# A change to a kernel

A Trainium2 kernel in raw Bass. Each change is traced through the code before it is run; then its result is given, and at the end why.

## The inputs

From the reference program:

~~~python
D_MODEL = 1024
BATCH = 1
SEQ = 256
DEPTH = 1
GRID_W = 64
CTX_LEN = 256
N_MIXERS = 2
MIXER_DELTA = 0
MIXER_HYENA = 1
N_DELTA_LAYERS = (DEPTH - MIXER_DELTA + N_MIXERS - 1) // N_MIXERS
N_HYENA_LAYERS = (DEPTH - MIXER_HYENA + N_MIXERS - 1) // N_MIXERS
EPS = 1e-6
DN_HEAD_DIM = 128
DN_HEADS = D_MODEL // DN_HEAD_DIM
DN_INNER = DN_HEADS * DN_HEAD_DIM
DN_CONV = 5
DN_CHUNK = 64
DN_CHUNK_LOG2 = 6
DN_PROJ = 4 * DN_INNER + 4 * DN_HEADS
HY_WIDTH = D_MODEL
HY_SHORT = 3
HY_BANDS = 16
HY_EMB = 1 + 2 * HY_BANDS
HY_FF = 64
HY_FAST = 0.3
HY_SLOW = 1.5
HY_TARGET = 1e-2
PEER_HEADS = 8
PEER_NKEYS = 128
PEER_EXPERTS = PEER_NKEYS * PEER_NKEYS
PEER_DK = 256
PEER_TOPK = 16
PEER_BLOCK = 128
DEPTH_2 = 2
D_MIX = D_MODEL
SSD_WIDTH = D_MIX // 2
SSD_HEAD_DIM = 64
SSD_HEADS = SSD_WIDTH // SSD_HEAD_DIM
SSD_GROUPS = 2
SSD_STATE = 64
SSD_CONV = 4
SSD_CONV_DIM = SSD_WIDTH + 2 * SSD_GROUPS * SSD_STATE
SSD_CHUNK = 128
DT_MIN = 0.001
DT_MAX = 0.1
HGRN_WIDTH = D_MIX // 4
def setup_inputs(seed=0):
    out = dict(first_inputs(seed))
    for name, value in second_inputs(seed + 1).items():
        if name != "x":
            out[name + "_2"] = value
    return out
def setup_inputs(seed=0):
    import zlib
    import numpy as np
    out = dict(_drawn_inputs(seed))
    spreads = {}
    factors = {'norm_g': 3.61,
     'dn_norm_g': 5.266,
     'norm_mix_g_2': 3.36,
     'norm_ffn_g_2': 3.298,
     'final_norm_g_2': 2.896,
     'conv_b_2': 6.155,
     'ssd_d_2': 2.807,
     'ssd_norm_g_2': 5.566,
     'hgrn_lower_bounds_2': 6.656,
     'hgrn_norm_g_2': 8.0,
     'b_grp_2': 6.705,
     'b_exp_2': 5.292}
    for name, (base, spread) in spreads.items():
        noise = np.random.default_rng([zlib.crc32(name.encode()), seed]).standard_normal(out[name].shape)
        drawn = base * np.exp(spread * noise) if base else spread * noise
        out[name] = jnp.asarray(drawn.astype(out[name].dtype))
    for name, factor in factors.items():
        out[name] = (out[name] * factor).astype(out[name].dtype)
    return out
~~~

## The kernel

This version passes the check below. Parts that the changes do not touch are left out, as marked.

~~~python
from contextlib import ExitStack
import numpy as np
import concourse.bass as bass
from concourse import mybir
F32 = mybir.dt.float32
U32 = mybir.dt.uint32
F32R = mybir.dt.float32r
ALU = mybir.AluOpType
ACT = mybir.ActivationFunctionType
AX = mybir.AxisListType.X
P = 128
T = 256
NT = T // P
D = 1024
KC = D // P
EPS = 1e-6
CW = 512
SLOT = KC * CW
NRING = 3
DN_H = 8
DN_BLOCK = 64
ROWS, ROW_W = 4, 64
# ... lines 23 to 28 stand in the diff
GATE_FLOOR = 1e-30
NGRP, EPG, NEXP, FE = 4, 8, 32, 256
LEVELS = 7
TRI = P * 3
NEG = -3.0e38
def shape_constants():
    i = np.arange(P)
    row, col = i[:, None], i[None, :]
    parts = {}
    parts["ident"] = row == col
# ... lines 39 to 77 left out
    out, at = [], {}
    n = 0
    for k, v in parts.items():
        at[k] = (n, v.shape[1])
# ... lines 82 to 85 left out
class Steps:
    def __init__(self, sem, names, base=0, done=None):
        self.sem, self.names, self.at = sem, names, {n: base + i + 1 for i, n in enumerate(names)}
# ... lines 89 to 96 left out
    def wait(self, eng, name):
        eng.wait_ge(self.sem, self.at[name])
class Chain:
    def __init__(self, eng, sem):
        self.eng, self.sem, self.n = eng, sem, 0
# ... lines 102 to 105 left out
def bc(ap, axis, n):
    v = ap.unsqueeze(axis)
    shape = list(v.shape)
    shape[axis] = n
    return v.broadcast_to(shape)
def build(nc, io):
    ctx = ExitStack()
    with ctx:
        def sb(name, shape, dt=F32):
            return ctx.enter_context(nc.sbuf_tensor(name, shape, dt))
        def sem(name):
            return ctx.enter_context(nc.semaphore(name))
        WORDS = NRING * SLOT + 32768 + 3 * P + 2 * NT * D + D + 3 * T + 256 + 1536
        slab_at = (nc.sbuf_base + 31) // 32 * 32
        ring = sb("ring", [P, WORDS])
        RB = NRING * SLOT
# ... lines 122 to 127 left out
        def r32(word, *shape):
            over.append(nc.alloc_sbuf_tensor_at(f"over{len(over)}", [P, *shape], F32R, offset=slab_at + 4 * word))
            v = over[-1][tuple(slice(None) for _ in range(len(shape) + 1))]
            return v, v.bitcast(F32)
        cst = fixed(3 * P)
        ident, ones, iota = cst[:, 0:P], cst[:, P:2 * P], cst[:, 2 * P:3 * P]
        X_at = taken[0]
        X = fixed(NT * D).rearrange("p (t d) -> p t d", t=NT)
        hT_at = taken[0]
        hT = fixed(KC * T).rearrange("p (k t) -> p k t", k=KC)
        GT_at = taken[0]
        GT = fixed(D)
        idx = fixed(3 * T).rearrange("p (a t) -> p a t", a=3)
        sm = fixed(256)
        spare_at = taken[0]
        PS = ctx.enter_context(nc.psum_tensor("PS", [P, 8, 512], F32))
        def arena(off, *shape):
            n = int(np.prod(shape))
            v = ring[:, RB + off:RB + off + n]
            if len(shape) == 1:
                return v
            names = "abcd"[:len(shape)]
            return v.rearrange(f"p ({' '.join(names)}) -> p {' '.join(names)}",
                               **{names[i]: shape[i] for i in range(1, len(shape))})
        MOD = arena(26624, 6, D)
# ... lines 153 to 164 left out
        stream = []
# ... lines 166 to 169 left out
        def ring_load(src):
            n = len(free_at)
            free_at.append(None)
            def load(sp):
# ... lines 174 to 179 left out
                sp.dma_start(dst, src).then_inc(s_ring[n % NRING], 16)
# ... lines 181 to 191 left out
        def exact3(out, lhs, rhs, start, stop):
            nc.tensor.matmul(out, lhs[0], rhs[0], start=start, stop=False)
            nc.tensor.matmul(out, lhs[0], rhs[1], start=False, stop=False)
            return nc.tensor.matmul(out, lhs[1], rhs[0], start=False, stop=stop)
        NOW, LATER = 4, 8 + 12 * LAYERS
        GRP = 4
        CHUNK = GRP * CW
        silu_c = sm[:, 184:184 + 3 * KC].rearrange("p (a k) -> p a k", a=3)
        mod_row = nc.dram_tensor("mod_row", (LATER, CW), F32).ap()
# ... lines 201 to 204 left out
        def chunk_src(w, g, k):
            return w[GRP * g:GRP * g + GRP, :, k * CW:(k + 1) * CW].rearrange("n p c -> p n c")
        def chunk_view(words):
            return words.rearrange("p (n c) -> p n c", n=GRP)
        def mod_chunk(bank, chunk, k, cond):
            for j in range(GRP):
                ins = nc.tensor.matmul(PS[32 * j:32 * j + 32, bank, :], cond, chunk[:, j, :], start=k == 0, stop=False,
                                       tile_position=(0, 32 * j))
            return ins
        def mod_bias(bank, bias):
            for j in range(GRP):
                ins = nc.tensor.matmul(PS[32 * j:32 * j + 32, bank, :], ones[0:1, 0:32], bias[:, j, :], start=False, stop=True,
                                       tile_position=(0, 32 * j))
            return ins
        def load_mod_now(sp, layer, part):
            lo, hi = ((0, 2), (2, 6))[part]
            src = mod_row[8 + 12 * layer + 2 * lo:8 + 12 * layer + 2 * hi].rearrange("n c -> (n c)").unsqueeze(0)
            sp.dma_start(MOD[:, lo:hi, :].rearrange("p a b -> p (a b)"),
                         src.broadcast_to([P, (hi - lo) * D])).then_inc(s_mod[1 + 2 * layer + part], 16)
# ... lines 224 to 226 left out
        def load_gain(g_dram):
            gain_loads.append(g_dram)
            n = len(gain_loads)
            def pool(e, c):
                e.dma_start(GT, g_dram.unsqueeze(0).broadcast_to([P, D])).then_inc(s_gain, 16)
# ... lines 232 to 311 left out
                dv_s.mark(nc.vector.scalar_tensor_tensor(A, cols[:, :, 1, :], 1.0, bc(gcol, 1, 2), ALU.add, ALU.mult), "A")
# ... lines 313 to 319 left out
                def part(k):
                    e.wait_ge(s_chunk[k], 16)
                    mod_chunk(0, chunks[k], k, rep[:, k, :])
# ... lines 323 to 354 left out
        def out_norm_stage(tag, rows, rT, first, gain, tmp, pool, mods, sc, sh, dest, A, sq, HN, split=None, logits=None, early=None):
# ... lines 356 to 650 left out
        sq = hT.rearrange("p k t -> p (k t)").rearrange("p (a c) -> p a c", a=4)
# ... lines 652 to 661 left out
        V, K = ([(w, t, b) for b in range(2) for t in range(NQ)] for w in "vk")
# ... lines 663 to 710 left out
            def row(g):
                dn2_pe.wait(e, ("c", KC * g + KC - 1))
                dn2_ac.mark(A.copy(c_row[:, g, :], PS[:, 3 + g, :]), ("row", g))
# ... lines 714 to 777 left out
            c(D_.tensor_copy(Gc, tr_bank("G")[:, 0:64].rearrange("p (t c) -> p t c", t=NQ)))
            c(D_.tensor_copy(Gtot, tr_bank("G")[:, 64:128].rearrange("p (t c) -> p t c", t=NQ)))
# ... lines 780 to 805 left out
            def sums(g):
                if g:
                    dn2_ac.wait(e, ("rt", g - 1))
                for j in range(4):
                    i = 4 * g + j
                    dn2_ac.wait(e, ("sq", i))
                    dn2_pe.mark(nc.tensor.matmul(PS[32 * j:32 * j + 32, 0, :], ones[:, 0:32], sq[:, j, :], start=True, stop=True,
                                                 tile_position=(0, 32 * j)), ("ss", i))
# ... lines 814 to 819 left out
                    dn2_pe.mark(nc.tensor.matmul(PS[:, 1 + i % 2, :], pick, rn[:, i // 4 % 2, :], start=True, stop=True), ("bc", i))
# ... lines 821 to 855 left out
                    nc.tensor.matmul(tr_bank("G")[:, o:o + 8], MASK[m], g16[:, t, d * 8:d * 8 + 8], start=True, stop=True)
                ins = nc.tensor.matmul(tr_bank("G")[:, 64 + t * 16:80 + t * 16], ones, g16[:, t, :], start=True, stop=True)
# ... lines 858 to 873 left out
        HB = DN_BLOCK
# ... lines 875 to 881 left out
        buf = []
# ... lines 883 to 1196 left out
        def dl_dve_prog(e, c):
# ... lines 1198 to 1228 left out
            def q_decay(gi):
                for d in range(2):
                    dl_ac[d].wait(e, (gi, "eG"))
                    g, tk = buf[d][f"qg{gi % 2}"], slice(tile(d, gi) * P, tile(d, gi) * P + P)
# ... lines 1233 to 1263 left out
            def update(gi):
# ... lines 1265 to 1268 left out
                for d in range(2):
                    s = state[:, d, heads(gi), :]
                    dl_pe[d].wait(e, (gi, "ds"))
                    dl_dv[d].wait(e, (gi, "sg"))
                    dl_dv[d].mark(V.tensor_tensor(s, s, wide(d, "ds"), ALU.add), (gi, "s"))
# ... lines 1274 to 1365 left out
        def pool_delta(e, c):
            blank = ring[:, spare_at + 5 * P:spare_at + 5 * P + CW]
            c(nc.gpsimd.memset(blank, 0.0))
            for home in y_homes:
                e.dma_start(home.rearrange("(p a) (b d) -> p (a b) d", p=P, d=CW),
                            blank.unsqueeze(1).broadcast_to([P, 4 * D // CW, CW])).then_inc(s_blank, 16)
            e.dma_start(mod_row[GRP:2 * GRP, :], c_row[0:P:32, 1, :]).then_inc(s_crow, 16)
            e.wait_ge(s_crow, 32)
            e.dma_start(MOD[:, 2:6, :].rearrange("p a b -> p (a b)"),
                        mod_row[0:2 * GRP].rearrange("n c -> (n c)").unsqueeze(0).broadcast_to([P, 4 * D])).then_inc(s_mod[0], 16)
            e.dma_start(ngb, io["dn_ng"].unsqueeze(0).broadcast_to([P, P])).then_inc(s_ng, 16)
# ... lines 1377 to 1379 left out
        def delta_read(sp):
            for d in range(2):
                dl_pe[d].wait(sp, dl_pe[d].names[-1])
        stream.append(delta_read)
# ... lines 1384 to 1396 stand in the diff
            def load(sp):
                for n in range(lo, hi):
                    g, k = n // KC, n % KC
                    if n >= LBUF:
                        pq_pe.wait(sp, ("l", n - LBUF))
                    sp.dma_start(l_buf[n % LBUF], chunk_src(io["mod_w"], 2 + g, k)).then_inc(s_lw[n % LBUF], 16)
                    if k == LBUF:
                        sp.dma_start(l_bias[g % 2].rearrange("p n c -> p (n c)"),
                                     io["mod_b"][8 + GRP * g:8 + GRP * g + GRP].rearrange("n c -> (n c)").unsqueeze(0)
# ... lines 1406 to 1409 left out
        stream.append(lambda sp: dno_pe.wait(sp, ("mm", 1, 1)))
# ... lines 1411 to 1413 left out
        NPH = 2 * PH
# ... lines 1415 to 1425 left out
        triple, found = arena(15360, PICKS), arena(15616, PICKS).bitcast(U32)
        third, word = [arena(12928 + i * PICKS, 2 * NT, PH // 2 * TOPK) for i in range(2)]
        shift = arena(12928 + 2 * PICKS, 2 * NT, PH // 2 * TOPK).bitcast(U32)
        three = arena(12928 + 3 * PICKS, 2, NT, PH // 2, NW)
        TS = arena(15872, NT, PH, TOPK)
        pos = arena(16128, NT, PH, TOPK)
# ... lines 1432 to 1437 stand in the diff
        score_units = [(i, t) for i, (lo, hi) in enumerate(BATCH) for t in ((None,) if hi - lo == 2 else range(NT))]
        ss_names = [("s", i, t) for i, t in score_units]
        tr_names = [("tr", a) for a in range(3)]
        L_AT, NSB = 5, 3
        l_bank = [3, 7, 6] + [4, 5, 6]
        def after_q(n):
            return [x for x in ss_names if BATCH[x[1]][1] == n] if n < NPH else []
        pq_pe = steps("pe", [x for n in range(NPH) for x in [("q", n)] + after_q(n) + ([("l", n - L_AT)] if n >= L_AT else [])] +
                      ss_names[-NT:] + [("l", m) for m in range(NPH - L_AT, NG0 * KC)] + tr_names)
# ... lines 1447 to 1456 left out
        def pool_pq(e, c):
# ... lines 1458 to 1462 left out
            for q in range(2):
                e.wait_ge(s_lrow[q], 16 * ((NG0 + 1 - q) // 2))
        def row_out(e, g):
            e.dma_start(mod_row[8 + GRP * g:8 + GRP * g + GRP, :],
                        ring[0:P:32, spare_at + g % 2 * CW:spare_at + (g % 2 + 1) * CW]).then_inc(s_lrow[g % 2], 16)
# ... lines 1468 to 1471 left out
        def pe_pq(e, c):
            def scores(names):
                e.wait_ge(s_pk, 16)
                for x in names:
# ... lines 1476 to 1480 left out
                    at = 0
# ... lines 1482 to 1487 left out
            def vectors(m):
                g, k = m // KC, m % KC
                e.wait_ge(s_lw[m % LBUF], 16 * (m // LBUF + 1))
# ... lines 1491 to 1511 left out
            pq_dv.wait(e, "sel")
# ... lines 1513 to 1517 left out
        def act_pq(e, c):
            def scores(names):
                for x in names:
                    pq_pe.wait(e, x)
                    pq_ac.mark(nc.scalar.copy(*unit_view(x[1], x[2], PS[:, 4 + ss_names.index(x) % NSB, :])), x)
            pq_ac.mark(nc.scalar.copy(GT, MOD[:, 5, :]), "gt")
            for n in range(NPH):
                pq_pe.wait(e, ("q", n))
# ... lines 1526 to 1528 left out
            for g in range(NG0):
                pq_pe.wait(e, ("l", KC * g + KC - 1))
# ... lines 1531 to 1534 left out
        def dve_pq(e, c):
# ... lines 1536 to 1579 left out
            def pick(h0):
                hs = slice(h0, h0 + HH)
                picked = partf[:, :, :, hs, :].rearrange("p a t h k -> p (a t) (h k)")
                at = [(three[:, a, t], U1h[:, t, hs, a, :]) for a in range(2) for t in range(NT)]
# ... lines 1584 to 1611 left out
            g = sel[:, 2].rearrange("p t (h k) -> p t h k", h=PH)
            for t in range(NT):
                ins = V.tensor_tensor(g[:, t], TS[:, t], TS[:, t, :, 0:1].broadcast_to([P, PH, TOPK]), ALU.subtract)
            pq_dv.mark(ins, "max")
            pq_ac.wait(e, "exp")
            g16v = sel[:, 2].rearrange("p t (h k) -> p (t h) k", h=PH)
# ... lines 1618 to 1664 stand in the diff
            equal(0)
            for n in range(NGR):
# ... lines 1667 to 1677 stand in the diff
                e.wait_ge(s_scaled_a, n + 1)
                if n >= 4:
                    e.wait_ge(s_gev, n - 3)
                for q in range(GQ):
                    ins = nc.tensor.matmul(PS[:, n % 4, q * NK:(q + 1) * NK], hot[:, n % NHOT, 0, q, :],
                                           hot[:, n % NHOT, 1, q, :], start=True, stop=True)
# ... lines 1684 to 1691 stand in the diff
                    w_pe.mark(ins, ("l", m))
            e.wait_ge(s_gmm, NGR)
            return w_pe
        def act_g(e, c):
            def scale(n):
# ... lines 1697 to 1703 stand in the diff
            for n in range(NGR):
                if n + 2 < NGR:
                    scale(n + 2)
                e.wait_ge(s_gmm, n + 1)
                nc.scalar.copy(G[:, :, n * GQ:n * GQ + GQ],
                               PS[:, n % 4, :].rearrange("p (q j) -> p j q", q=GQ)).then_inc(s_gev, 1)
                for m in w_at.get(n, ()):
# ... lines 1711 to 1867 stand in the diff
            two = final is not None and mix is not None
            A, HN = arena(12288 + D, D), arena(12288 + 4 * D, NT, D)
            ss1 = [[("ss", t, 0), ("half", t), ("ss", t, 1), ("rt", t)] for t in range(NT)]
            ss2 = [[("ss2", t), ("rt2", t)] if two else [] for t in range(NT)]
# ... lines 1872 to 1878 left out
            def cols(s):
# ... lines 1880 to 1882 left out
            def act(e, c):
                A_ = nc.scalar
                def squares(t, s):
                    dv_s.wait(e, ("x", t, s))
                    ac_s.mark(A_.activation(sq2[:, cols(s)], X[:, t, cols(s)], ACT.Square,
                                            accum_out=sm[:, 2 * t + s:2 * t + s + 1]), ("ss", t, s))
# ... lines 1889 to 1894 left out
                def second_half(t):
                    squares(t, 1)
                    ac_s.mark(A_.activation(sm[:, 8 + t:9 + t], sm[:, 2 * t + 1:2 * t + 2], ACT.Sqrt, bias=sm[:, 4 + t:5 + t],
                                            scale=1.0 / D), ("rt", t))
# ... lines 1899 to 1907 left out
                def out(t):
                    if mix is not None:
                        pe_s.wait(e, ("hT", t, 1))
# ... lines 1911 to 1920 left out
            def dve(e, c):
# ... lines 1922 to 1945 left out
                def mix_norm(t):
                    ac_s.wait(e, ("rt2" if two else "rt", t))
                    at = 12 + t if two else 8 + t
# ... lines 1949 to 1951 left out
                def out(t):
                    pe_s.wait(e, ("hT", t, 0))
# ... lines 1954 to 2015 left out
            else:
                s_out = sem("s_store")
                def sp_store(sp):
                    for t in range(NT):
                        dv_s.wait(sp, ("n", t))
                        sp.dma_start(store[t], X[:, t, :]).then_inc(s_out, 16)
                    sp.wait_ge(s_out, 16 * NT)
                stage(tag, dve=dve, act=act)
                stream.append(sp_store)
            return dv_s
        gain_mix = arena(4096, D)
        wdt_raw = ring[:, spare_at:spare_at + 64]
# ... lines 2028 to 2034 stand in the diff
        NSEG = 3
        SEG = ((0, 0), (0, 1), (1, 1))
        for layer in range(LAYERS):
            L = f"l{layer}_"
            release_ring("peer_experts" if layer == 0 else "l0_experts")
            load_wdt(layer)
            first_in = len(free_at)
            for s in (0, 1, 6, 2, 3, 5, 7):
                w = io[f"w_in{layer}"][s]
                ring_load(w if s != 3 else w.rearrange("p (k c) -> p k c", c=CW)[:, :, 0:T])
# ... lines 2045 to 2050 stand in the diff
                tail_stage("peer_out", GT, 0, final=peer_gb, mix=mix, gb_mix=gain_mix, loaded=((s_fin, 16), (s_lin[0], 32)))
            else:
                tails.append(tail_stage("l0_moe_out", None, 20480, mix=mix, gb_mix=GT, loaded=((s_next[0], 16), (s_lin[1], 16))))
            mcn = ("lev_mask", "lev_sum", "cos", "sin", "ret_decay", "inc3", "swap")
# ... lines 2055 to 2080 left out
            def proj(L=L, layer=layer, first_in=first_in):
# ... lines 2082 to 2088 left out
                s_whi, s_wuse, s_xhi, s_xlo = (sem(L + n) for n in ("whi", "wuse", "phi", "plo"))
# ... lines 2090 to 2110 left out
                def pool(e, c):
                    def load(dst, src, s):
                        e.dma_start(dst, src).then_inc(s, 16)
                    def row(a, k):
                        return a.unsqueeze(0).broadcast_to([P, k])
# ... lines 2116 to 2125 left out
                def pe(e, c):
                    keep_clock(3, 7)
                    for p, groups in enumerate(SL):
                        if p >= 2:
                            ac_s.wait(e, SL[p - 2][-1])
                        for q in range(4):
                            u = 4 * p + q
                            if p == 0:
                                e.wait_ge(s_xlo, q + 1)
                            lo_s.wait(e, u)
                            w = whi[u % 3][0], wlo[u % 3]
                            for k2 in range(2):
                                k = 2 * q + k2
                                for g in groups:
# ... lines 2140 to 2145 left out
                                    else:
                                        tk = slice(g[2] * P, (g[2] + 1) * P)
# ... lines 2148 to 2174 left out
                def out_of_psum(e, p, g):
                    A = nc.scalar
                    pe_s.wait(e, g)
                    if g[0] == "T":
                        i = g[1]
                        src = PS[:, bank(p, g):bank(p, g) + 2, 0:T]
# ... lines 2181 to 2201 left out
                def act(e, c):
                    A = nc.scalar
                    for u in range(NU):
                        if u < 4:
                            A.copy(xhi[:, 2 * u:2 * u + 2, :], hT[:, 2 * u:2 * u + 2, :]).then_inc(s_xhi, 1)
# ... lines 2207 to 2234 left out
                def dve(e, c):
# ... lines 2236 to 2249 left out
                    for u in range(NU):
                        if u < 4:
                            e.wait_ge(s_xhi, u + 1)
                            V.tensor_tensor(xlo[:, 2 * u:2 * u + 2, :], hT[:, 2 * u:2 * u + 2, :], xhi32[:, 2 * u:2 * u + 2, :],
                                            ALU.subtract).then_inc(s_xlo, 1)
# ... lines 2255 to 2364 left out
                    def sums(b):
                        for a in range(4):
                            hp, ch = a // 2, a % 2
                            lf = logf[:, ch, hp * P:(hp + 1) * P]
                            if b == 0:
                                ins = nc.tensor.matmul(PS[:, 4 + a, :], lf, lev_sum[:, 0:4, :], start=True, stop=True)
                            else:
                                ac_s.wait(e, ("ex", 0, a))
                                nc.tensor.matmul(PS[:, 4 + a, 0:3 * P], lf, lev_sum[:, 4:7, :], start=True, stop=True)
                                ins = nc.tensor.matmul(PS[:, 4 + a, 3 * P:], lf, lev_sum[:, 7 + ch, :], start=True, stop=True)
                            pe_s.mark(ins, ("sum", b, a))
# ... lines 2376 to 2633 left out
            NXR, NRAW, CHW = 3, 16, SLOT // 2
            NOWHERE = 65536.0
            STAT = 0
            NTWO, NONE, NPAIR = 3, 7, 15
# ... lines 2638 to 2756 left out
            def experts(L=L, mo_pe=mo_pe, mo_ac=mo_ac, mo_dv=mo_dv, router_logits=router_logits, s_rt=s_rt, chunk_at=chunk_at,
# ... lines 2758 to 2945 left out
                def pe(e, c):
                    T_ = nc.tensor
                    def landed(r, kind):
                        n = chunk_no[r, kind]
                        q = (n + FIRST_RAW) % NRAW
                        e.wait_ge(s_raw[q], chunk_at[n])
                        return raws[q]
                    def strips(ranks):
                        w = P // len(ranks)
                        return [(r, slice(q * w, q * w + w), (0, q * w) if q or w < P else None) for q, r in enumerate(ranks)]
                    def gate_up_part(kind, ranks, bank, x, ks=range(KC)):
                        w = {r: landed(r, kind).rearrange("p (k f) -> p k f", k=KC) for r in ranks}
                        half = slice(0, FE) if kind == "A" else slice(FE, 2 * FE)
                        for k in ks:
                            for r, cols, at in strips(ranks):
                                ins = T_.matmul(PS[cols, bank, half], x[:, k, cols], w[r][:, k, :], start=k == 0, stop=k == KC - 1,
                                                tile_position=at)
# ... lines 2963 to 2982 left out
                    def turn(i):
# ... lines 2984 to 3042 left out
                def pool(e, c):
                    def column(b, f):
                        return bass.IndirectOffsetOnAxis(ap=where[:, f * NBLK + b:f * NBLK + b + 1], axis=0)
                    def gather(i):
                        if i >= NXR:
                            mo_pe.wait(e, ("X", i - NXR))
                        e.indirect_dma_start(out=xr[i % NXR], out_offset=None, in_=x_rows, in_offset=column(blocks[i][0], 1),
                                             bounds_check=T - 1, oob_is_err=False).then_inc(s_xg[i % NXR], 16)
                    def scatter(i):
                        mo_dv.wait(e, ("y", i))
                        e.indirect_dma_start(out=y_rows, out_offset=column(blocks[i][0], 0), in_=yb[i % 2], in_offset=None,
                                             bounds_check=2 * T - 1, oob_is_err=False).then_inc(s_sc[i % 2], 16)
                    e.dma_start(x_rows.rearrange("(t p) d -> p t d", p=P), HN).then_inc(s_xrow, 16)
# ... lines 3056 to 3107 left out
def layout(i):
# ... lines 3109 to 3112 left out
    a["mod_w"] = np.concatenate([ada[4:]] + [slots(i["w_ada_2"][l]) for l in range(LAYERS)])
    a["mod_b"] = np.concatenate([i["ada_b"][0][4 * CW:]] + [i["b_ada_2"][l] for l in range(LAYERS)]).reshape(-1, CW)
# ... lines 3115 to 3118 left out
    a["dn_wba"] = np.ascontiguousarray(w[:, 4 * D:]).reshape(P, KC * 32)
    a["dn_cw"] = np.ascontiguousarray(i["dn_conv_w"][0].reshape(DN_TAPS, 24, P).transpose(2, 1, 0)).reshape(P, 24 * DN_TAPS)
    a["dn_alog"], a["dn_dt"] = i["dn_a_log"].reshape(16), i["dn_dt_bias"].reshape(16)
    a["dn_ng"] = i["dn_norm_g"][0]
# ... lines 3123 to 3130 stand in the diff
        cut = np.cumsum([512, 768, 8, 256, 256, 256, 256, 256, 256, 256, 256])[:-1]
        z, xbc, dt, hq, hf, hi, hg, rq, rk, rv, rg = np.split(w, cut, axis=1)
        def swap(m):
            return m.reshape(D, RE_H, 2, HD // 2)[:, :, ::-1].reshape(D, RE_H * HD)
        a[f"w_in{l}"] = slots(np.concatenate([xbc, hq, hf, rq, rk, swap(rq), swap(rk), hf, z, hi, hg, rv, rg], 1))
        a[f"w_dt{l}"] = np.ascontiguousarray(dt).reshape(P, KC * 8)
        a[f"ng_mix{l}"], a[f"ng_ffn{l}"] = i["norm_mix_g_2"][l], i["norm_ffn_g_2"][l]
        cw = np.concatenate([i["conv_w_2"][l], i["conv_b_2"][l][None]], 0)
        a[f"conv{l}"] = np.ascontiguousarray(cw.reshape(5, 6, P).transpose(2, 1, 0)).reshape(P, 30)
# ... lines 3140 to 3157 left out
    io = {k[3:]: nc.dram_tensor(k, v.shape, mybir.dt.from_np(v.dtype), kind="ExternalInput").ap()
          for k, v in arrays.items()}
# ... lines 3160 to 3163 left out
~~~

## The check

Each version is built for the chip and then run in the instruction-level simulator with its race detector on. The run must end, and the outputs must be finite and agree with the reference within bounds. A version can fail by a data race, a semaphore race, a deadlock, NaN or inf, wrong values, a read of memory that it has not written, or a refusal by the build. The simulator fills memory that was never written with NaN and refuses most reads of bytes that still belong to an earlier tile. The race detector takes semaphore waits and drains, with what follows from them, as order. Queue order serves between TensorE's matmuls and transposes, except in the row-tile case below; on another engine it does not order a compute instruction's write after an earlier compute instruction's read, whatever the distance. It also counts as data races, when nothing orders them, two engines on one PSUM bank and 32-partition quadrant, reads included; two matmuls from different row tiles of one tiling mode into one bank and quadrant; and two Pool instructions in which different Q7 cores both read or both write the same 16 partitions, the cores being counted from each operand's start partition. A wait on an engine's compute instruction covers its earlier compute instructions. Most reads of SBUF or PSUM bytes last written under another tensor's name are refused, padding included.

## Change 1, to the kernel above

~~~diff
--- before.py
+++ after.py
@@ -23,6 +23,8 @@
 DN_TAPS = 5
 DN_PAD = (DN_TAPS - 1) // 2
 PH, NK, TOPK = 8, 128, 16
+SP_T = 96
+DN_T = T - SP_T
 LAYERS = 2
 SSD_H, HG_H, RE_H, HD = 8, 4, 4, 64
 TAPS2 = 4
@@ -1384,13 +1386,13 @@
         first_wo = ring_loads(io["dn_wo"], 2)
         dno_pe = out_norm_stage("dn_out", gate, arena(16384, KC, T), first_wo, MOD[:, 2, :], arena(12800, CW),
                                 pool=load_gain(io["norm_g1"]), mods=0, sc=MOD[:, 4, :], sh=MOD[:, 3, :], dest=hT,
-                                A=arena(6144, D), sq=arena(7168, D), HN=arena(4096, NT, D))
+                                A=arena(6144, D), sq=arena(7168, D), HN=arena(26624, NT, D))
         first_q = len(free_at)
         NG = (LATER - 8) // GRP
         NG0 = NG // LAYERS
         LBUF = 4
         l_buf = [chunk_view(arena(18432 + q * CHUNK, CHUNK)) for q in range(LBUF)]
-        l_bias = [MOD[0:1, 2 * q:2 * q + 2, :].rearrange("p a (b c) -> p (a b) c", c=CW) for q in range(2)]
+        l_bias = [MOD[0:1, 2 * q + 2:2 * q + 4, :].rearrange("p a (b c) -> p (a b) c", c=CW) for q in range(2)]
         l_row = [ring[:, spare_at + q * CW:spare_at + (q + 1) * CW] for q in range(2)]
         s_lw, s_lb, s_lrow = [sem(f"l_w{q}") for q in range(LBUF)], [sem(f"l_bias{q}") for q in range(2)], [sem(f"l_row{q}") for q in range(2)]
         def load_l(lo, hi):
@@ -1432,6 +1434,9 @@
         part = arena(16384, 2, NT, PH, TOPK)
         partf = arena(16896, 2, NT, PH, TOPK)
         sel = arena(17408, 3, NT, PH * TOPK)
+        row_no = ring[:, spare_at + 2 * CW:spare_at + 2 * CW + P].bitcast(U32)
+        row_gate = ring[:, spare_at + 2 * CW + P:spare_at + 2 * CW + 2 * P]
+        row_hid = ring[:, spare_at + 2 * CW + 2 * P:spare_at + 2 * CW + 3 * P]
         s_pk = sem("s_pk")
         sq_names = [("q", n) for n in range(NPH)]
         BATCH = [(0, 2), (2, 4), (4, 8), (8, 12), (12, 16)]
@@ -1618,47 +1623,57 @@
             c(V.tensor_reduce(sm[:, 144:160], g16v, AX, ALU.add))
             c(V.reciprocal(sm[:, 144:160], sm[:, 144:160]))
             pq_dv.mark(V.tensor_tensor(g16v, g16v, bc(sm[:, 144:160], 2, TOPK), ALU.mult), "sel")
+            few = slice(0, SP_T)
+            c(V.scalar_tensor_tensor(row_hid[few], sel[few, 0, 0, :], float(NK), sel[few, 1, 0, :], ALU.mult, ALU.add))
+            c(V.tensor_copy(row_no[few], row_hid[few]))
+            c(V.tensor_copy(row_gate[few], sel[few, 2, 0, :]))
             for a in range(3):
                 pq_pe.wait(e, ("tr", a))
                 pq_dv.mark(V.tensor_copy(idx[:, a, :], PS[:, a, 0:T]), ("tr", a))
             return pq_dv
         stage("peer_route", pool=pool_pq, pe=pe_pq, act=act_pq, dve=dve_pq)
-        G = arena(0, NK, T)
+        G = arena(0, NK, DN_T)
         GQ = 4
         NHOT = 4
         hot = ring[:, 8192:12288].rearrange("p (b a q k) -> p b a q k", b=NHOT, a=2, q=GQ)
         s_equal, s_scaled, s_scaled_a = sem("g_equal"), sem("g_scaled"), sem("g_scaled_a")
         s_gmm, s_gev = sem("s_gmm"), sem("s_gev")
-        NGR = T // GQ
-        w_buf = [chunk_view(ring[:, 4096 + q * CHUNK:4096 + (q + 1) * CHUNK]) for q in range(2)]
-        w_bias = ring[0:1, 4096 - CHUNK:4096].rearrange("p (n c) -> p n c", n=GRP)
-        s_ww, s_wb = [sem(f"w_mod{q}") for q in range(2)], sem("w_bias")
+        NGR = DN_T // GQ
+        WBUF = 4
+        w_buf = [chunk_view(arena(at, CHUNK)) for at in (20480, 22528, 24576, 28672)]
+        w_bias = ring[0:1, RB + 30720:RB + 30720 + CHUNK].rearrange("p (n c) -> p n c", n=GRP)
+        s_wb = sem("w_bias")
+        W0 = NG0 * KC // WBUF
         w_at = {}
         for m in range(NG0 * KC):
-            w_at.setdefault(3 + (m * 5) // 2, []).append(m)
+            w_at.setdefault(1 + (m * 3) // 2, []).append(m)
         w_pe = Steps(sem("w_pe"), [("l", m) for m in range(NG0 * KC)])
         w_ac = Steps(sem("w_act"), [("row", g) for g in range(NG0)])
         def load_w(sp):
+            pq_pe.wait(sp, ("l", NG0 * KC - 1))
             for m in range(NG0 * KC):
                 g, k = m // KC, m % KC
-                if m >= 2:
-                    w_pe.wait(sp, ("l", m - 2))
-                sp.dma_start(w_buf[m % 2], chunk_src(io["mod_w"], 2 + NG0 + g, k)).then_inc(s_ww[m % 2], 16)
-                if k == 2:
+                if m >= WBUF:
+                    w_pe.wait(sp, ("l", m - WBUF))
+                sp.dma_start(w_buf[m % WBUF], chunk_src(io["mod_w"], 2 + NG0 + g, k)).then_inc(s_lw[m % WBUF], 16)
+                if k == WBUF:
                     first = 8 + GRP * (NG0 + g)
                     sp.dma_start(w_bias.rearrange("p n c -> p (n c)"),
                                  io["mod_b"][first:first + GRP].rearrange("n c -> (n c)").unsqueeze(0)).then_inc(s_wb, 16)
         stream.append(load_w)
         def act_rows(n):
             return 2 if n % 2 else 3
+        def first_token(n):
+            return SP_T + n * GQ
         def dve_g(e, c):
             def equal(n):
                 if n >= NHOT:
                     e.wait_ge(s_gmm, n - NHOT + 1)
+                t = first_token(n)
                 nc.vector.tensor_tensor(hot[:, n % NHOT], iota.unsqueeze(1).unsqueeze(1).broadcast_to([P, 2, GQ, P]),
-                                        bc(idx[:, 0:2, n * GQ:n * GQ + GQ], 3, P), ALU.is_equal).then_inc(s_equal, 1)
+                                        bc(idx[:, 0:2, t:t + GQ], 3, P), ALU.is_equal).then_inc(s_equal, 1)
             def scale(n):
-                at, t = act_rows(n), n * GQ
+                at, t = act_rows(n), first_token(n)
                 row = hot[:, n % NHOT, 1, at:GQ, :]
                 e.wait_ge(s_equal, n + 1)
                 nc.vector.tensor_tensor(row, row, bc(idx[:, 2, t + at:t + GQ], 2, P), ALU.mult).then_inc(s_scaled, 1)
@@ -1667,11 +1682,7 @@
                 if n + 1 < NGR:
                     equal(n + 1)
                 scale(n)
-            e.wait_ge(s_xhi, 1)
-            nc.vector.tensor_tensor(xs_lo, hT, xs_hi32, ALU.subtract).then_inc(s_xlo, 1)
-            peer_lo(e, 0, 0)
-            e.wait_ge(s_lo, 1)
-            e.wait_ge(s_xlo, 1)
+            e.wait_ge(s_scaled, NGR)
         def pe_g(e, c):
             for n in range(NGR):
                 e.wait_ge(s_scaled, n + 1)
@@ -1684,8 +1695,8 @@
                 ins.then_inc(s_gmm, 1)
                 for m in w_at.get(n, ()):
                     g, k = m // KC, m % KC
-                    e.wait_ge(s_ww[m % 2], 16 * (m // 2 + 1))
-                    ins = mod_chunk(l_bank[NG0 + g], w_buf[m % 2], k, silu_c[:, 2, k:k + 1].broadcast_to([P, 32]))
+                    e.wait_ge(s_lw[m % WBUF], 16 * (W0 + m // WBUF + 1))
+                    ins = mod_chunk(l_bank[NG0 + g], w_buf[m % WBUF], k, silu_c[:, 2, k:k + 1].broadcast_to([P, 32]))
                     if k == KC - 1:
                         e.wait_ge(s_wb, 16 * (g + 1))
                         ins = mod_bias(l_bank[NG0 + g], w_bias)
@@ -1697,7 +1708,8 @@
                 e.wait_ge(s_equal, n + 1)
                 for q in range(act_rows(n)):
                     row = hot[:, n % NHOT, 1, q, :]
-                    ins = nc.scalar.activation(row, row, ACT.Copy, scale=idx[:, 2, n * GQ + q:n * GQ + q + 1])
+                    t = first_token(n) + q
+                    ins = nc.scalar.activation(row, row, ACT.Copy, scale=idx[:, 2, t:t + 1])
                 ins.then_inc(s_scaled_a, 1)
             scale(0)
             scale(1)
@@ -1711,157 +1723,161 @@
                     if m % KC == KC - 1:
                         w_pe.wait(e, ("l", m))
                         w_ac.mark(row_copy(e, NG0 + m // KC), ("row", m // KC))
-                if n == NGR // 2:
-                    e.wait_ge(s_px, 16)
-                    nc.scalar.copy(xs_hi, hT).then_inc(s_xhi, 1)
-                if n == NGR - 3:
-                    w_pe.wait(e, ("l", NG0 * KC - 1))
-                    peer_hi(e, 0, 0)
             e.wait_ge(s_gev, NGR)
-            e.wait_ge(s_xhi, 1)
-            e.wait_ge(s_hi, 1)
             return w_ac
         def pool_g(e, c):
-            e.dma_start(x_home, X.rearrange("p t d -> p (t d)")).then_inc(s_px, 16)
             for g in range(NG0):
                 w_ac.wait(e, ("row", g))
                 row_out(e, NG0 + g)
             for q in range(2):
                 e.wait_ge(s_lrow[q], 8 * NG)
         stage("peer_weights", dve=dve_g, pe=pe_g, act=act_g, pool=pool_g)
-        NPART = 2 * NK
+        NPAIR, NDEEP = NK // 2, 3
         PW = KC * P
-        PRAW = [ring[:, q * PW:(q + 1) * PW] for q in range(4)]
-        PSPL = [r32(4 * PW + q * 2 * PW, 2, PW) for q in range(4)]
-        xs, xs32 = r32(X_at, 2, KC, T)
-        xs_hi, xs_hi32, xs_lo = xs[:, 0], xs32[:, 0], xs[:, 1]
-        act_h = ring[:, spare_at:spare_at + 2 * T].rearrange("p (b t) -> p b t", b=2)
-        coef, coef32 = r32(spare_at + 2 * T, 2, 2, T)
-        x_home = nc.dram_tensor("x_home", (P, NT * D), F32).ap()
-        p_ld = [sem(f"p_ld{q}") for q in range(4)]
-        s_px, s_hi, s_lo, s_use = sem("p_x"), sem("p_hi"), sem("p_lo"), sem("p_use")
-        s_gelu, s_coef, s_chi, s_xhi, s_xlo = sem("p_gelu"), sem("p_coef"), sem("p_chi"), sem("p_xhi"), sem("p_xlo")
-        s_cs, s_sum, s_half = sem("p_cs"), sem("p_sum"), sem("p_half")
-        PEEL = 3
-        def pairs(e, body):
-            for m in range(PEEL):
-                body(m, 2 * m + 1, m)
-            with e.Fori(0, (NK - 1 - PEEL) // 4) as i:
-                for q in range(4):
-                    body(i * 4 + (PEEL + q), i * 8 + (2 * (PEEL + q) + 1), 4 + PEEL + q)
+        u_pair = [ring[:, 4 * PW * q:4 * PW * q + 2 * PW].rearrange("p (a k e) -> p a k e", a=2, k=KC) for q in range(NDEEP)]
+        v_pair = [ring[:, 4 * PW * q + 2 * PW:4 * PW * q + 4 * PW].rearrange("p (a d) -> p a d", a=2) for q in range(NDEEP)]
+        act_h = ring[:, spare_at:spare_at + 2 * DN_T].rearrange("p (b t) -> p b t", b=2)
+        coef = ring[:, spare_at + 2 * DN_T:spare_at + 4 * DN_T].rearrange("p (b t) -> p b t", b=2)
+        few = slice(0, SP_T)
+        x_row = arena(26624, D)[few]
+        y_row = arena(25600, D)[few]
+        NROW = 8
+        row_buf = [arena(at, D)[few] for at in (20480, 21504, 22528, 23552, 24576, 28672, 29696, 30720)]
+        y_strip = arena(31744, 2 * P)
+        u_rows, v_rows = io["peer_ur"], io["peer_v"].rearrange("a b d -> (a b) d")
+        s_raw, raw_sum = [sem(f"e_raw{q}") for q in range(16)], [0] * 16
+        s_row, s_up, s_down = s_raw[0:NROW], s_raw[NROW:NROW + NDEEP], s_raw[NROW + NDEEP:NROW + 2 * NDEEP]
+        for r in range(2 * NK):
+            raw_sum[r % NROW] += 16
+        for p in range(NPAIR):
+            raw_sum[NROW + p % NDEEP] += 16
+            raw_sum[NROW + NDEEP + p % NDEEP] += 16
+        s_hid, s_gelu, s_coef, s_y = sem("p_hid"), sem("p_gelu"), sem("p_coef"), sem("p_y")
+        s_gone, s_row_gelu, s_row_coef, s_yrow = sem("p_row_gone"), sem("p_row_gelu"), sem("p_row_coef"), sem("p_y_row")
+        s_strips, s_strip_out = sem("p_strips"), sem("p_strip_out")
         def load_peer(sp):
             for n in range(first_q + 1, first_q + 4):
                 free_at[n][0].wait(sp, free_at[n][1])
-            def part(src, n, s, turn):
-                if s == 2:
-                    w_pe.wait(sp, ("l", NG0 * KC - 1))
-                if s >= 4:
-                    sp.wait_ge(s_lo, n - 3)
-                sp.dma_start(PRAW[s % 4], src).then_inc(p_ld[s % 4], 16)
-            part(io["peer_u"][0], 0, 0, 0)
-            def body(m, n, mm):
-                s = 2 * mm + 1
-                part(io["peer_u"][m + 1], n, s, 0)
-                part(io["peer_v"][:, m, :], n + 1, s + 1, 0)
-            pairs(sp, body)
-            part(io["peer_v"][:, NK - 1, :], NPART - 1, NPART - 1, 0)
+            for p in range(NPAIR):
+                q = p % NDEEP
+                if p == 2:
+                    sp.wait_ge(s_gmm, NGR)
+                if p >= NDEEP:
+                    sp.wait_ge(s_hid, 2 * (p - NDEEP) + 2)
+                sp.dma_start(u_pair[q].rearrange("p a k e -> p (a k e)"), io["peer_u"][p]).then_inc(s_up[q], 16)
+                if p >= NDEEP:
+                    sp.wait_ge(s_y, 2 * (p - NDEEP) + 2)
+                sp.dma_start(v_pair[q], io["peer_v"][:, 2 * p:2 * p + 2, :]).then_inc(s_down[q], 16)
             sp.wait_ge(s_coef, 112)
             sp.dma_start(peer_gb, io["final_g"].unsqueeze(0).broadcast_to([P, D])).then_inc(s_fin, 16)
             sp.dma_start(gain_mix, io["ng_mix0"].unsqueeze(0).broadcast_to([P, D])).then_inc(s_lin[0], 16)
+            sp.wait_ge(s_gone, NK)
             load_mod_now(sp, 0, 0)
         stream.append(load_peer)
-        def ld_wait(e, n, s):
-            if isinstance(n, int):
-                e.wait_ge(p_ld[n % 4], 16 * (n // 4 + 1))
-            else:
-                e.wait_ge(p_ld[s % 4], n * 4 + (16 - 4 * (s % 4)))
         def pool_x(e, c):
-            e.wait_ge(s_use, NPART - 2)
-            e.dma_start(X.rearrange("p t d -> p (t d)"), x_home).then_inc(s_px, 16)
-            e.wait_ge(s_px, 32)
-        def peer_hi(e, n, s):
-            ld_wait(e, n, s)
-            if s >= 4:
-                e.wait_ge(s_use, n - 3)
-            nc.scalar.copy(PSPL[s % 4][0][:, 0, :], PRAW[s % 4]).then_inc(s_hi, 1)
-        def peer_lo(e, n, s):
-            e.wait_ge(s_hi, n + 1)
-            nc.vector.tensor_tensor(PSPL[s % 4][0][:, 1, :], PRAW[s % 4], PSPL[s % 4][1][:, 0, :], ALU.subtract).then_inc(s_lo, 1)
+            for r in range(2 * NK):
+                if r >= NROW:
+                    e.wait_ge(s_gone, r - NROW + 1)
+                at = r % NK
+                e.indirect_dma_start(out=row_buf[r % NROW], out_offset=None, in_=u_rows if r < NK else v_rows,
+                                     in_offset=bass.IndirectOffsetOnAxis(ap=row_no[few, at:at + 1], axis=0),
+                                     bounds_check=NK * NK - 1, oob_is_err=False).then_inc(s_row[r % NROW], 16)
+            e.wait_ge(s_gone, 2 * NK)
         def act_x(e, c):
-            def gelu(m, mm):
-                e.wait_ge(s_use, 1 if mm == 0 else m * 2)
-                if mm >= 2:
+            for m in range(NK):
+                b = m % 2
+                e.wait_ge(s_hid, m + 1)
+                if m >= 2:
                     e.wait_ge(s_coef, m - 1)
-                nc.scalar.copy(act_h[:, mm % 2, :], PS[:, mm % 2, T:2 * T]).then_inc(s_half, 1)
-                e.wait_ge(s_sum, m + 1)
-                nc.scalar.activation(act_h[:, mm % 2, :], act_h[:, mm % 2, :], ACT.Gelu).then_inc(s_gelu, 1)
-            def body(m, n, mm):
-                s = 2 * mm + 1
-                peer_hi(e, n, s)
-                peer_hi(e, n + 1, s + 1)
-                gelu(m, mm)
-            pairs(e, body)
-            peer_hi(e, NPART - 1, NPART - 1)
-            gelu(NK - 1, NK - 1)
+                nc.scalar.activation(act_h[:, b, :], PS[:, b, 0:DN_T], ACT.Gelu).then_inc(s_gelu, 1)
+                if m == NPAIR:
+                    e.wait_ge(s_gone, NK)
+                    nc.scalar.activation(row_hid[few], row_hid[few], ACT.Gelu).then_inc(s_row_gelu, 1)
             e.wait_ge(s_gelu, NK)
         def dve_x(e, c):
             V = nc.vector
-            def sums(m, mm):
-                b = mm % 2
-                e.wait_ge(s_half, m + 1)
-                V.tensor_tensor(act_h[:, b, :], act_h[:, b, :], PS[:, b, 0:T], ALU.add).then_inc(s_sum, 1)
-            def coefs(m, mm):
-                b = mm % 2
+            def up_row(r):
+                buf = row_buf[r % NROW]
+                e.wait_ge(s_row[r % NROW], 16 * (r // NROW + 1))
+                V.scalar_tensor_tensor(buf, buf, 1.0, x_row, ALU.mult, ALU.mult,
+                                       accum_out=row_hid[few, r:r + 1]).then_inc(s_gone, 1)
+            def down_row(r):
+                buf, w = row_buf[r % NROW], row_hid[few, r - NK:r - NK + 1]
+                e.wait_ge(s_row[r % NROW], 16 * (r // NROW + 1))
+                if r == NK:
+                    V.tensor_scalar(y_row, buf, w, None, ALU.mult).then_inc(s_gone, 1)
+                else:
+                    e.wait_ge(s_gone, r)
+                    V.scalar_tensor_tensor(y_row, buf, w, y_row, ALU.mult, ALU.add).then_inc(s_gone, 1)
+            def row(r):
+                if r < NK:
+                    up_row(r)
+                else:
+                    down_row(r)
+            for m in range(NK):
+                b = m % 2
                 e.wait_ge(s_gelu, m + 1)
-                V.tensor_tensor(act_h[:, b, :], act_h[:, b, :], G[:, bass.ds(m, 1), :].rearrange("p a t -> p (a t)"),
-                                ALU.mult).then_inc(s_cs, 1)
-                e.wait_ge(s_cs, m + 1)
-                if mm >= 2:
-                    e.wait_ge(s_use, m * 2 - 1)
-                V.tensor_copy(coef[:, b, 0, :], act_h[:, b, :]).then_inc(s_chi, 1)
-                e.wait_ge(s_chi, m + 1)
-                V.tensor_tensor(coef[:, b, 1, :], act_h[:, b, :], coef32[:, b, 0, :], ALU.subtract).then_inc(s_coef, 1)
-            def body(m, n, mm):
-                s = 2 * mm + 1
-                peer_lo(e, n, s)
-                peer_lo(e, n + 1, s + 1)
-                sums(m, mm)
-                coefs(m, mm)
-            pairs(e, body)
-            peer_lo(e, NPART - 1, NPART - 1)
-            sums(NK - 1, NK - 1)
-            coefs(NK - 1, NK - 1)
-            e.wait_ge(s_coef, NK)
+                if m >= 2:
+                    e.wait_ge(s_y, m - 1)
+                V.tensor_tensor(coef[:, b, :], act_h[:, b, :], G[:, m, :], ALU.mult).then_inc(s_coef, 1)
+                if m == NPAIR:
+                    e.wait_ge(s_row_gelu, 1)
+                    V.tensor_tensor(row_hid[few], row_hid[few], row_gate[few], ALU.mult).then_inc(s_row_coef, 1)
+                    e.wait_ge(s_row_coef, 1)
+                row(2 * m)
+                row(2 * m + 1)
+            e.wait_ge(s_strips, 1)
+            V.tensor_copy(y_strip, PS[:, 3, 0:2 * P]).then_inc(s_strip_out, 1)
+            e.wait_ge(s_gone, 2 * NK)
+            e.wait_ge(s_strip_out, 1)
         def pe_x(e, c):
-            def hid(j, n, s, jj):
-                e.wait_ge(s_lo, n + 1)
-                if jj >= 2:
-                    e.wait_ge(s_sum, j - 1)
-                w = PSPL[s % 4][0].rearrange("p h (k e) -> p h k e", k=KC)
-                both = PS[:, jj % 2, :].rearrange("p (a t) -> p a t", a=2)
-                for k in range(KC - 1):
-                    nc.tensor.matmul(both, w[:, 0, k, :], xs[:, :, k, :], start=k == 0, stop=False)
+            STRIP = 2 * P
+            def hid(m):
+                p, q = m // 2, m // 2 % NDEEP
+                e.wait_ge(s_up[q], 16 * (p // NDEEP + 1))
+                if m >= 2:
+                    e.wait_ge(s_gelu, m - 1)
                 for k in range(KC):
-                    nc.tensor.matmul(PS[:, jj % 2, 0:T], w[:, 1, k, :], xs_hi[:, k, :], start=False, stop=False)
-                nc.tensor.matmul(both, w[:, 0, KC - 1, :], xs[:, :, KC - 1, :], start=False, stop=True).then_inc(s_use, 1)
-            def y(m, n, s, mm, start=False, stop=False):
-                e.wait_ge(s_lo, n + 1)
+                    ins = nc.tensor.matmul(PS[:, m % 2, 0:DN_T], u_pair[q][:, m % 2, k, :], hT[:, k, SP_T:T],
+                                           start=k == 0, stop=k == KC - 1)
+                ins.then_inc(s_hid, 1)
+            def strips(m):
+                q = m // 2 % NDEEP
+                for j in range(4):
+                    ins = nc.tensor.matmul(PS[32 * j:32 * j + 32, 3, 0:STRIP], coef[:, m % 2, 0:32],
+                                           v_pair[q][:, m % 2, STRIP * j:STRIP * j + STRIP], start=m == 0, stop=m == NK - 1,
+                                           tile_position=(0, 32 * j))
+                return ins
+            def whole(m):
+                q = m // 2 % NDEEP
+                for h in range(2):
+                    ins = nc.tensor.matmul(PS[:, 6 + h, :], coef[:, m % 2, 32:DN_T], v_pair[q][:, m % 2, h * CW:(h + 1) * CW],
+                                           start=m == 0, stop=m == NK - 1)
+                return ins
+            def y(m):
+                p, q = m // 2, m // 2 % NDEEP
+                e.wait_ge(s_down[q], 16 * (p // NDEEP + 1))
                 e.wait_ge(s_coef, m + 1)
-                v, cf = PSPL[s % 4][0], coef[:, mm % 2]
-                for t in range(NT):
-                    for h in range(2):
-                        cols, tk = slice(h * CW, (h + 1) * CW), slice(t * P, (t + 1) * P)
-                        ins = exact3(PS[:, 4 + 2 * t + h, :], (cf[:, 0, tk], cf[:, 1, tk]), (v[:, 0, cols], v[:, 1, cols]),
-                                     start, stop)
-                ins.then_inc(s_use, 1)
-            e.wait_ge(s_xlo, 1)
-            hid(0, 0, 0, 0)
-            def body(m, n, mm):
-                hid(m + 1, n, 2 * mm + 1, mm + 1)
-                y(m, n + 1, 2 * mm + 2, mm, start=mm == 0)
-            pairs(e, body)
-            y(NK - 1, NPART - 1, NPART - 1, NK - 1, stop=True)
-            e.wait_ge(s_use, NPART)
+                if m < NK - 1:
+                    strips(m)
+                else:
+                    strips(m).then_inc(s_strips, 1)
+                whole(m).then_inc(s_y, 1)
+            hid(0)
+            for m in range(NK):
+                if m + 1 < NK:
+                    hid(m + 1)
+                y(m)
+            e.wait_ge(s_gone, 2 * NK)
+            for h in range(2):
+                nc.tensor.matmul(PS[few, 4 + h, :], ident[few, few], y_row[:, h * CW:(h + 1) * CW], start=True, stop=True)
+            e.wait_ge(s_strip_out, 1)
+            for j in range(4):
+                ins = nc.tensor.matmul(PS[SP_T:P, 4 + j // 2, j % 2 * STRIP:j % 2 * STRIP + STRIP], ident[:, 32 * j:32 * j + 32],
+                                       y_strip, start=True, stop=True, tile_position=(0, 96))
+            ins.then_inc(s_yrow, 1)
+            e.wait_ge(s_y, NK)
+            e.wait_ge(s_yrow, 1)
         stage("peer_experts", pool=pool_x, pe=pe_x, act=act_x, dve=dve_x)
         def tail_stage(tag, gain, off, final=None, mix=None, gb_mix=None, store=None, loaded=()):
             tmp, sq2 = arena(off, CW), arena(off + 2 * D, D)
@@ -2028,7 +2044,6 @@
         peer_gb = arena(D, D)
         tails = []
         s_next = [sem(f"l{layer}_next") for layer in range(LAYERS)]
-        s_raw, raw_sum = [sem(f"e_raw{q}") for q in range(16)], [0] * 16
         s_fin, s_lin = sem("s_fin"), [sem(f"l{layer}_in") for layer in range(LAYERS)]
         def load_wdt(layer):
             stream.append(lambda sp: sp.dma_start(wdt_raw, io[f"w_dt{layer}"]).then_inc(s_lin[layer], 16))
@@ -2045,6 +2060,8 @@
                 if s == 6:
                     if layer:
                         stream.append(lambda sp: tails[0].wait(sp, ("x", 1, 1)))
+                    if not layer:
+                        stream.append(lambda sp: sp.wait_ge(s_gone, 2 * NK))
                     load_mod(layer, 1)
             mix = (MOD[:, 1, :], MOD[:, 0, :], 1 + 2 * layer)
             if layer == 0:
@@ -3123,8 +3140,10 @@
     a["dn_wo"] = slots(i["dn_w_out"][0])
     a["peer_wq"] = slots(i["peer_w_q"][0])
     a["peer_kT"] = np.ascontiguousarray(i["peer_keys"][0].reshape(16, NK, P).transpose(2, 0, 1)).reshape(P, 16 * NK)
-    a["peer_u"] = np.ascontiguousarray(i["peer_u"][0].reshape(NK, NK, P, KC).transpose(1, 2, 3, 0)).reshape(NK, P, KC * P)
+    u = i["peer_u"][0].reshape(NK, NK // 2, 2, P, KC)
+    a["peer_u"] = np.ascontiguousarray(u.transpose(1, 3, 2, 4, 0)).reshape(NK // 2, P, 2 * KC * P)
     a["peer_v"] = i["peer_v"][0].reshape(NK, NK, D)
+    a["peer_ur"] = i["peer_u"][0]
     a["final_g"] = i["final_g"]
     for l in range(LAYERS):
         w = i["w_in_2"][l]
~~~

### Trace

1. Hunks in order.
   - Constants: SP_T=96, DN_T=160.
   - dn_out: HN moves to arena 26624 (MOD rows 0:2), l_bias to MOD rows 2:6 on partition 0.
   - peer_route: row_no, row_gate and row_hid in spare words 1024..1408.
   - peer_weights: G becomes [128,160] per partition, NGR=40, four w_buf in the arena, s_lw reused, and the split of hT and X dropped.
   - peer_experts: rewritten. Tokens 96..255 go by dense fp32 pairs, tokens 0..95 by Pool gathers plus DVE dots. New: semaphores s_raw (moved up), s_hid, s_gone, s_y and others; banks 0, 1, 3, 4 to 7; constant `NPAIR, NDEEP = NK // 2, 3`.
   - Layer loop: s_raw definition removed, `s_gone` wait before `load_mod(0,1)`.
   - layout: peer_u paired, peer_ur added.

2. Arena map. G takes 128*160 = 20480 words, 0..20480. w_buf takes 20480..26624 and 28672..30720; w_bias takes 30720..32768 on partition 0. HN is 26624..28672, so x_row (26624..27648) is outside both. l_bias sits at 28672..32768. Nothing printed writes x_row between dn_out and the experts.

3. Does l_bias[1] (MOD 4:6) overwrite MOD[:,5] before `pq_ac.mark(nc.scalar.copy(GT, MOD[:, 5, :]), "gt")` reads it? It is loaded at n=12, after `pq_pe.wait(sp, ("l", 8))`, which PE reaches after q(13). The PSUM-reuse wait of q(n) on ScalarE is in lines left out. The old kernel did not have this overlap, so it stays a small doubt.

4. s_lw counts. The 24 l chunks leave each of four semaphores at 96, and W0=6. Chunk m=0 waits for 16*7=112 and m=23 for 16*(6+5+1)=192, the twelfth load on its semaphore. `pq_pe.wait(sp, ("l", NG0 * KC - 1))` comes before the first. w_bias at m=12 waits for l(8), after the bias matmul of m=7. w_at ends at 1+34=35, below 40. These agree.

5. The new DVE operations in route: `c(...)` on row_hid, row_no, row_gate. The first c's wait, if Chain waits after each instruction as its use suggests (its body is left out), covers the earlier "sel" write, so row_gate reads finished data. The indices are below 16384, exact in fp32. The spare region ends at 1408 of 1536.

6. Gathers: row r+8 is issued after `s_gone >= r+1`, which DVE gives only after waiting for row r's load, so one DMA is in flight per s_row semaphore. u_pair[2] at ring 8192 overlaps hot; `if p == 2: sp.wait_ge(s_gmm, NGR)` closes it. For p>=3, u waits on s_hid and v on s_y for pair p-3.

7. PSUM: hid alternates banks 0 and 1 behind `s_gelu >= m-1`. Strips use bank 3 in four column tiles of one row tile. whole uses 6 and 7. The final identity matmuls write banks 4 and 5, quadrants 0-2 and then 3. The two starts in quadrant 3 of one bank only clear written bits, and nothing accumulates there. The columns 256j match bank 4+j//2. Legal, by the Trainium skill's PSUM page.

8. Intended handover with NPAIR=64: DVE does rows 2m and 2m+1, so s_gone is 128 after m=63. ScalarE at m=64 waits for s_gone 128, applies Gelu to row_hid, and DVE at m=64 waits for s_row_gelu. No cycle at that value.

9. Does NPAIR still equal 64 when those bodies run? The layer loop contains `NTWO, NONE, NPAIR = 3, 7, 15`, indented at loop-body level beside `def experts(L=L, ...)`. That is in `build`, the same function scope as `NPAIR, NDEEP = NK // 2, 3`. `load_peer`, `act_x` and `dve_x` read NPAIR as a free variable of `build`, with no default argument, so each sees its value at call time.

10. When are they called? SP stream functions are collected in `stream`. `free_at.append(None)` is filled later. In layer 1, `stream.append(lambda sp: tails[0].wait(sp, ("x", 1, 1)))` is queued before `tails.append(...)` executes in the same iteration, so stream functions cannot run when queued. Stage bodies in the loop bind `L=L, layer=layer, first_in=first_in` as defaults, which is needed only when they run after the loop variables move on. The body of `stage` is left out, but these lines point to emission after the whole of `build` has been walked. The value read is then 15. The `raw_sum` loop over NPAIR runs at once, with 64, so the two uses disagree.

11. Run with 15. DVE: m=0..14 gives rows 0..29, so s_gone = 30. At m=15 it computes coef(15), then `e.wait_ge(s_row_gelu, 1)` before `row(30)`. ScalarE: after gelu(15), `if m == NPAIR` holds, and `e.wait_ge(s_gone, NK)` asks for 128. Only DVE raises s_gone, and it is stuck at 30. DVE waits for ScalarE, ScalarE for DVE: a cycle.

12. If only the SP stream is deferred, `for p in range(NPAIR)` loads pairs 0..14. PE's hid(30) is pair 15, q=0, and waits for `16*(5+1)=96` on s_up[0], while p=0,3,6,9,12 give 80. SP then stands at `s_coef >= 112`, which needs more pairs. This hangs too. Nothing in the printed lines restores the value.

13. Remaining places. load_mod(0,1) overwrites y_strip at MOD[:,5,0:256]. The s_gone wait alone does not order PE's read of it; the preceding ring loads depend on release_ring, whose body is left out. `accum_out` on scalar_tensor_tensor: the Trainium skill does not say whether it is offered, so a build refusal is a lesser possibility.

14. Weighing: the arithmetic, banks and semaphore counts hold at 64. The rebinding of NPAIR to 15 gives a hang on every schedule once bodies are emitted late, and the stream alone suffices. Expected result: deadlock in peer_experts.

Verdict before the run: it deadlocks (chance of passing: 14 in 100).

### Result

The version deadlocked.

~~~text
DeadlockException: Deadlock detected!
simulate(): machine quiescent with 31 timeline(s) still parked — deadlock:
  Core 0: DVE waits for ACT, ACT waits for DVE.
  Core 0: DVE is stuck at I-5827 (TensorTensor, kernel.py:1825): p_row_gelu (Sem192) is 0 and must be >= 1. ACT I-2818 (Activation, kernel.py:1795) would add 1, but ACT is stuck at it.
  Core 0: ACT is stuck at I-2818 (Activation, kernel.py:1795): p_row_gone (Sem191) is 30 and must be >= 128. DVE I-5830 (TensorScalarPtr, kernel.py:1802) would add 1, but comes 2 instructions after I-5827, where DVE is stuck; 22
~~~

## Trying a fix

Steps 9 to 11 found it. The late bodies read `NPAIR` as 15: DVE has finished rows 0 to 29, so p_row_gone is 30, and waits for p_row_gelu; ACT waits for 128. The experts' loads and both handovers need `NK // 2`, which nothing rebinds.

~~~diff
--- before.py
+++ after.py
@@ -1733,5 +1733,5 @@
                 e.wait_ge(s_lrow[q], 8 * NG)
         stage("peer_weights", dve=dve_g, pe=pe_g, act=act_g, pool=pool_g)
-        NPAIR, NDEEP = NK // 2, 3
+        NDEEP = 3
         PW = KC * P
         u_pair = [ring[:, 4 * PW * q:4 * PW * q + 2 * PW].rearrange("p (a k e) -> p a k e", a=2, k=KC) for q in range(NDEEP)]
@@ -1750,5 +1750,5 @@
         for r in range(2 * NK):
             raw_sum[r % NROW] += 16
-        for p in range(NPAIR):
+        for p in range(NK // 2):
             raw_sum[NROW + p % NDEEP] += 16
             raw_sum[NROW + NDEEP + p % NDEEP] += 16
@@ -1759,5 +1759,5 @@
             for n in range(first_q + 1, first_q + 4):
                 free_at[n][0].wait(sp, free_at[n][1])
-            for p in range(NPAIR):
+            for p in range(NK // 2):
                 q = p % NDEEP
                 if p == 2:
@@ -1791,5 +1791,5 @@
                     e.wait_ge(s_coef, m - 1)
                 nc.scalar.activation(act_h[:, b, :], PS[:, b, 0:DN_T], ACT.Gelu).then_inc(s_gelu, 1)
-                if m == NPAIR:
+                if m == NK // 2:
                     e.wait_ge(s_gone, NK)
                     nc.scalar.activation(row_hid[few], row_hid[few], ACT.Gelu).then_inc(s_row_gelu, 1)
@@ -1821,5 +1821,5 @@
                     e.wait_ge(s_y, m - 1)
                 V.tensor_tensor(coef[:, b, :], act_h[:, b, :], G[:, m, :], ALU.mult).then_inc(s_coef, 1)
-                if m == NPAIR:
+                if m == NK // 2:
                     e.wait_ge(s_row_gelu, 1)
                     V.tensor_tensor(row_hid[few], row_hid[few], row_gate[few], ALU.mult).then_inc(s_row_coef, 1)
~~~

SP now loads all 64 pairs, matching `raw_sum`. DVE has issued 128 up rows before m = 64, so the handover closes. No space or semaphore is added. What remains is what the hang hid: the last identity matmuls, the later users of `s_raw`, and `load_mod(0, 1)` over `y_strip`, which `s_gone` alone does not order and which likely rests on `release_ring`. A pass is somewhat more likely than not. Chance of passing: 66 in 100.

The patched version stopped with an error in the simulator.

~~~text
RuntimeError: Attempt to update semaphore #177 e_raw6 but it's being used by a software dma
~~~

### A second try, on top of the first

The first fault is gone: the deadlock no longer shows, and one that it hid does. The message says that e_raw6 is being used by a software DMA when something else would update it. `s_row` is `s_raw[0:NROW]`, so Pool's gathers, which are software DMAs, raise e_raw0 to e_raw7, and e_raw6 takes rows 6, 14 and on. `s_raw` also serves the chunk loads that `landed` waits for; their issuing line is left out, but they are likely SP's, by hardware. The change's sharing of these eight set it off. The gathers need semaphores of their own, and `raw_sum` must drop their counts. `s_up` and `s_down` are raised by SP alone, so they may stay. The change dropped 16 semaphores (four p_ld, two w_mod, ten others) and added eight, so eight more fit.

~~~diff
--- before.py
+++ after.py
@@ -1747,7 +1747,6 @@
         u_rows, v_rows = io["peer_ur"], io["peer_v"].rearrange("a b d -> (a b) d")
         s_raw, raw_sum = [sem(f"e_raw{q}") for q in range(16)], [0] * 16
-        s_row, s_up, s_down = s_raw[0:NROW], s_raw[NROW:NROW + NDEEP], s_raw[NROW + NDEEP:NROW + 2 * NDEEP]
-        for r in range(2 * NK):
-            raw_sum[r % NROW] += 16
+        s_row = [sem(f"p_ld{q}") for q in range(NROW)]
+        s_up, s_down = s_raw[NROW:NROW + NDEEP], s_raw[NROW + NDEEP:NROW + 2 * NDEEP]
         for p in range(NK // 2):
             raw_sum[NROW + p % NDEEP] += 16
~~~

Each p_ld semaphore is raised by Pool only, and its waits still count from zero to 16 times 32. The chunk loads on e_raw0 to e_raw7 start from zero again, as before the change, while e_raw8 to e_raw13 keep their sums in `raw_sum`. The semaphore total returns to the passing version's. Left are the order of `load_mod(0, 1)` against `y_strip`, the left-out use of `raw_sum` and the final values, so a pass is likely but not sure. Chance of passing: 74 in 100.

The patched version passed the check.

The pass confirms both repairs together; the first run had shown only the deadlock gone. The patched version was not run on a chip. It cures both faults, adds no wait, and gives up only the sharing of `s_raw[0:8]` with the gathers, for eight more semaphores. That SP issues the later chunk loads was a guess at left-out lines. `load_mod(0, 1)` passed beside `y_strip`, but which wait orders them is not shown. `NK // 2` in `load_peer` was not tested alone.

## Why change 1 failed

The deciding rule is Python's late binding: a nested body reads a free variable of `build` when it is called, not where it is defined. Before the change the peer bodies did not use NPAIR, so `NTWO, NONE, NPAIR = 3, 7, 15` could not reach them.

The circular waits are in the emitted program, so a chip would hang as well (not run); the Trainium skill's page on debugging hangs lists an unsatisfiable set of semaphore waits as a usual cause.

The second rule is read from the simulator's refusal: a semaphore in use by a software DMA cannot be updated by another kind of instruction. The message names the semaphore but not the instruction that tried the update, so that it was a hardware DMA is inferred. The Trainium skill's page on DMA makes a DMA issued from GpSimd software and one issued from SP hardware. Before the change the peer stage issued no gathers, and its loads from SP had their own p_ld semaphores, so that stage did not raise `s_raw`. What a chip does with such sharing is not shown.

The trace in hindsight. The forecast of a deadlock was right, and steps 9 to 11 decided it. Step 10 inferred late emission while the body of `stage` was left out; the message confirms it for `act_x` and `dve_x`.

Step 12 took the case in which only the SP stream is deferred. Its counts are right for 15 pairs, but no run shows that stall; the patched version replaces that use as well.

Step 6 counted the loads in flight on each `s_row` semaphore rightly, but no step asked what else raises the shared `s_raw`. Step 14 found that the semaphore counts hold at 64; the run with 64 then stopped on the kind of DMA behind a semaphore, which a count does not show.

Step 5 rested on Chain's unseen body. Step 13's question on `accum_out` is settled for the build, since the program reached simulation. The doubts of steps 3 and 13 about the overlaps in MOD did not come true in the passing run, though the lines that order those accesses stay left out.

To carry over. When a change adds a name to a long builder function whose nested bodies are called later, search the rest of that function for another assignment of the name, and rerun the bodies with the last value bound. When it reuses a semaphore, compare the kinds of DMA that raise it as well as the counts.
